# Attention-phase filler: the engine and pace of the weight splits, and an earlier schedule and new buffer placement for the LRU activations

A Trainium2 kernel in Tile, reviewed for correctness before it was run.

## The reference

~~~python
import jax, jax.numpy as jnp
from jax import lax
import numpy as np
D_MODEL = 1024
BATCH = 1
SEQ = 512
DEPTH = 1
N_HEADS = 16
HEAD_DIM = 64
N_KV = 4
HPG = N_HEADS // N_KV
ATTN_DIM = N_HEADS * HEAD_DIM
KV_DIM = N_KV * HEAD_DIM
CMP_BLOCK = 32
CMP_STRIDE = 16
CMP_HIDDEN = 256
SEL_BLOCK = 64
N_SEL = 16
WINDOW = 512
Q_BLOCK = 128
FORCE_BONUS = 1e4
LRU_WIDTH = 1024
LRU_BLOCKS = 16
LRU_BW = LRU_WIDTH // LRU_BLOCKS
CONV_W = 4
LRU_C = 8.0
D_FF = -(-8 * D_MODEL // 768) * 256
IN_DIM = ATTN_DIM + 6 * KV_DIM + 3 * N_HEADS + 2 * LRU_WIDTH + 2 * D_MODEL
EPS = 1e-6
kernel_name = "hybrid_nsa_rglru_gated_block"
def _rmsnorm(x, g):
    xf = x.astype(jnp.float32)
    y = xf * lax.rsqrt(jnp.mean(xf * xf, axis=-1, keepdims=True) + EPS)
    return (y * g.astype(jnp.float32)).astype(x.dtype)
def _masked_softmax(s, mask):
    s = jnp.where(mask, s.astype(jnp.float32), -1e30)
    m = jnp.max(s, axis=-1, keepdims=True)
    e = jnp.exp(s - m) * mask
    return e / jnp.maximum(jnp.sum(e, axis=-1, keepdims=True), 1e-30)
def _alibi_slopes():
    return np.power(2.0, -8.0 * np.arange(1, N_HEADS + 1) / N_HEADS).astype(np.float32)
def _cmp_to_sel_map(n_cmp, n_blk):
    cs = np.arange(n_cmp) * CMP_STRIDE
    ce = cs + CMP_BLOCK - 1
    bs = np.arange(n_blk) * SEL_BLOCK
    be = bs + SEL_BLOCK - 1
    return ((cs[:, None] <= be[None, :]) & (ce[:, None] >= bs[None, :])).astype(np.float32)
def _compress(kv, pos, w1, b1, w2, b2):
    B, T, G, D = kv.shape
    chunks = kv.reshape(B, T // CMP_STRIDE, CMP_STRIDE, G, D)
    blocks = jnp.concatenate([chunks[:, :-1], chunks[:, 1:]], axis=2) + pos[None, None, :, None, :]
    hid = jax.nn.gelu(jnp.einsum('bnlgd,ldf->bngf', blocks, w1) + b1)
    return jnp.einsum('bngf,fd->bngd', hid, w2) + b2
def _nsa(q, k_cmp, v_cmp, k_slc, v_slc, k_win, v_win, gates):
    B, T = q.shape[0], q.shape[1]
    n_cmp = k_cmp.shape[1]
    n_blk = T // SEL_BLOCK
    n_sel = min(N_SEL, n_blk)
    n_tok = n_sel * SEL_BLOCK
    scale = HEAD_DIM ** -0.5
    slopes = jnp.asarray(_alibi_slopes()).reshape(1, N_KV, HPG, 1, 1)
    cmp_end = jnp.arange(n_cmp) * CMP_STRIDE + CMP_BLOCK - 1
    blk_map = jnp.asarray(_cmp_to_sel_map(n_cmp, n_blk))
    kb = k_slc.reshape(B, n_blk, SEL_BLOCK, N_KV, HEAD_DIM).transpose(0, 3, 1, 2, 4)
    vb = v_slc.reshape(B, n_blk, SEL_BLOCK, N_KV, HEAD_DIM).transpose(0, 3, 1, 2, 4)
    k_pad = jnp.pad(k_win, ((0, 0), (WINDOW, 0), (0, 0), (0, 0)))
    v_pad = jnp.pad(v_win, ((0, 0), (WINDOW, 0), (0, 0), (0, 0)))
    b_ix = jnp.arange(B)[:, None, None, None]
    g_ix = jnp.arange(N_KV)[None, :, None, None]
    blk_ids = jnp.arange(n_blk)
    def block(i):
        qs = i * Q_BLOCK
        qb = lax.dynamic_slice_in_dim(q, qs, Q_BLOCK, axis=1)
        gb = lax.dynamic_slice_in_dim(gates, qs, Q_BLOCK, axis=1)
        t = qs + jnp.arange(Q_BLOCK)
        dist = (t[:, None] - cmp_end[None, :]).astype(jnp.float32)
        s = jnp.einsum('bqghd,bngd->bghqn', qb, k_cmp) * scale
        p_cmp = _masked_softmax(s - slopes * dist, dist >= 0)
        o_cmp = jnp.einsum('bghqn,bngd->bqghd', p_cmp.astype(v_cmp.dtype), v_cmp)
        imp = jnp.einsum('bghqn,nj->bgqj', p_cmp, blk_map)
        cur = (t // SEL_BLOCK)[:, None]
        forced = ((blk_ids == 0) | (blk_ids == cur) | (blk_ids == cur - 1)).astype(jnp.float32)
        valid = blk_ids[None, :] * SEL_BLOCK <= t[:, None]
        imp = jnp.where(valid, imp + FORCE_BONUS * forced, -1e30)
        _, idx = lax.top_k(imp, n_sel)
        k_sel = kb[b_ix, g_ix, idx].reshape(B, N_KV, Q_BLOCK, n_tok, HEAD_DIM)
        v_sel = vb[b_ix, g_ix, idx].reshape(B, N_KV, Q_BLOCK, n_tok, HEAD_DIM)
        s_pos = (idx[..., None] * SEL_BLOCK + jnp.arange(SEL_BLOCK)).reshape(B, N_KV, 1, Q_BLOCK, n_tok)
        dist = (t[None, None, None, :, None] - s_pos).astype(jnp.float32)
        s = jnp.einsum('bqghd,bgqmd->bghqm', qb, k_sel) * scale
        p = _masked_softmax(s - slopes * dist, dist >= 0)
        o_slc = jnp.einsum('bghqm,bgqmd->bqghd', p.astype(v_sel.dtype), v_sel)
        kw = lax.dynamic_slice_in_dim(k_pad, qs, WINDOW + Q_BLOCK, axis=1)
        vw = lax.dynamic_slice_in_dim(v_pad, qs, WINDOW + Q_BLOCK, axis=1)
        w_pos = qs - WINDOW + jnp.arange(WINDOW + Q_BLOCK)
        wd = t[:, None] - w_pos[None, :]
        wmask = (wd >= 0) & (wd < WINDOW) & (w_pos[None, :] >= 0)
        s = jnp.einsum('bqghd,bkgd->bghqk', qb, kw) * scale
        p = _masked_softmax(s - slopes * wd.astype(jnp.float32), wmask)
        o_win = jnp.einsum('bghqk,bkgd->bqghd', p.astype(vw.dtype), vw)
        o = gb[..., 0:1] * o_cmp + gb[..., 1:2] * o_slc + gb[..., 2:3] * o_win
        return o.reshape(B, Q_BLOCK, ATTN_DIM)
    out = lax.map(block, jnp.arange(T // Q_BLOCK))
    return out.transpose(1, 0, 2, 3).reshape(B, T, ATTN_DIM)
def _lin_combine(c1, c2):
    a1, b1 = c1
    a2, b2 = c2
    return a1 * a2, a2 * b1 + b2
def _rglru_branch(xb, gate, conv_w, conv_b, wa, ba, wi, bi, lam):
    B, T, W = xb.shape
    xc = lax.conv_general_dilated(xb, conv_w, window_strides=(1,), padding=[(CONV_W - 1, 0)],
                                  dimension_numbers=('NWC', 'WIO', 'NWC'),
                                  feature_group_count=LRU_WIDTH) + conv_b
    xr = xc.reshape(B, T, LRU_BLOCKS, LRU_BW)
    r = jax.nn.sigmoid(jnp.einsum('btnk,nkj->btnj', xr, wa).reshape(B, T, W) + ba)
    i = jax.nn.sigmoid(jnp.einsum('btnk,nkj->btnj', xr, wi).reshape(B, T, W) + bi)
    log_a = -LRU_C * r.astype(jnp.float32) * jax.nn.softplus(-lam.astype(jnp.float32))
    a = jnp.exp(log_a)
    b = jnp.sqrt(-jnp.expm1(2.0 * log_a)) * (i * xc).astype(jnp.float32)
    _, h = lax.associative_scan(_lin_combine, (a, b), axis=1)
    return h.astype(xb.dtype) * jax.nn.gelu(gate)
def _layer(x, norm1_g, w_in, q_norm_g, k_norm_g, cmp_pos_k, cmp_w1_k, cmp_b1_k, cmp_w2_k, cmp_b2_k,
           cmp_pos_v, cmp_w1_v, cmp_b1_v, cmp_w2_v, cmp_b2_v, conv_w, conv_b, lru_wa, lru_ba,
           lru_wi, lru_bi, lru_lambda, w_o_attn, w_o_lru, w_out, norm2_g, w_gate, w_up, w_down):
    B, T, _ = x.shape
    h = _rmsnorm(x, norm1_g)
    proj = h @ w_in
    o1 = ATTN_DIM
    o2 = o1 + 6 * KV_DIM
    o3 = o2 + 3 * N_HEADS
    o4 = o3 + LRU_WIDTH
    o5 = o4 + LRU_WIDTH
    q = _rmsnorm(proj[..., :o1].reshape(B, T, N_KV, HPG, HEAD_DIM), q_norm_g)
    kv = proj[..., o1:o2].reshape(B, T, 6, N_KV, HEAD_DIM)
    nsa_g = jax.nn.sigmoid(proj[..., o2:o3].reshape(B, T, N_KV, HPG, 3))
    lru_x = proj[..., o3:o4]
    lru_gate = proj[..., o4:o5]
    merge_g = jax.nn.sigmoid(proj[..., o5:].reshape(B, T, 2, D_MODEL))
    k_cmp = _rmsnorm(_compress(kv[:, :, 0], cmp_pos_k, cmp_w1_k, cmp_b1_k, cmp_w2_k, cmp_b2_k), k_norm_g[0])
    v_cmp = _compress(kv[:, :, 1], cmp_pos_v, cmp_w1_v, cmp_b1_v, cmp_w2_v, cmp_b2_v)
    k_slc = _rmsnorm(kv[:, :, 2], k_norm_g[1])
    k_win = _rmsnorm(kv[:, :, 4], k_norm_g[2])
    attn = _nsa(q, k_cmp, v_cmp, k_slc, kv[:, :, 3], k_win, kv[:, :, 5], nsa_g)
    lru = _rglru_branch(lru_x, lru_gate, conv_w, conv_b, lru_wa, lru_ba, lru_wi, lru_bi, lru_lambda)
    merged = merge_g[:, :, 0] * (attn @ w_o_attn) + merge_g[:, :, 1] * (lru @ w_o_lru)
    x = x + merged @ w_out
    h2 = _rmsnorm(x, norm2_g)
    return x + (jax.nn.silu(h2 @ w_gate) * (h2 @ w_up)) @ w_down
def setup_inputs(seed: int = 0) -> dict:
    key = jax.random.key(seed)
    ks = jax.random.split(key, 32)
    L = DEPTH
    nrm = lambda k, shape, fan: jax.random.normal(k, shape, jnp.float32) * (fan ** -0.5)
    small = lambda k, shape, s: jax.random.normal(k, shape, jnp.float32) * s
    u = jax.random.uniform(ks[31], (L, LRU_WIDTH), jnp.float32, minval=0.9, maxval=0.999)
    a0 = u ** (1.0 / LRU_C)
    return {
        "x": jax.random.normal(ks[0], (BATCH, SEQ, D_MODEL), jnp.float32),
        "norm1_g": 1.0 + small(ks[1], (L, D_MODEL), 0.02),
        "w_in": nrm(ks[2], (L, D_MODEL, IN_DIM), D_MODEL),
        "q_norm_g": 1.0 + small(ks[3], (L, HEAD_DIM), 0.02),
        "k_norm_g": 1.0 + small(ks[4], (L, 3, HEAD_DIM), 0.02),
        "cmp_pos_k": small(ks[5], (L, CMP_BLOCK, HEAD_DIM), 0.1),
        "cmp_w1_k": nrm(ks[6], (L, CMP_BLOCK, HEAD_DIM, CMP_HIDDEN), CMP_BLOCK * HEAD_DIM),
        "cmp_b1_k": small(ks[7], (L, CMP_HIDDEN), 0.01),
        "cmp_w2_k": nrm(ks[8], (L, CMP_HIDDEN, HEAD_DIM), CMP_HIDDEN),
        "cmp_b2_k": small(ks[9], (L, HEAD_DIM), 0.01),
        "cmp_pos_v": small(ks[10], (L, CMP_BLOCK, HEAD_DIM), 0.1),
        "cmp_w1_v": nrm(ks[11], (L, CMP_BLOCK, HEAD_DIM, CMP_HIDDEN), CMP_BLOCK * HEAD_DIM),
        "cmp_b1_v": small(ks[12], (L, CMP_HIDDEN), 0.01),
        "cmp_w2_v": nrm(ks[13], (L, CMP_HIDDEN, HEAD_DIM), CMP_HIDDEN),
        "cmp_b2_v": small(ks[14], (L, HEAD_DIM), 0.01),
        "conv_w": nrm(ks[15], (L, CONV_W, 1, LRU_WIDTH), CONV_W),
        "conv_b": small(ks[16], (L, LRU_WIDTH), 0.01),
        "lru_wa": nrm(ks[17], (L, LRU_BLOCKS, LRU_BW, LRU_BW), LRU_BW),
        "lru_ba": small(ks[18], (L, LRU_WIDTH), 0.01),
        "lru_wi": nrm(ks[19], (L, LRU_BLOCKS, LRU_BW, LRU_BW), LRU_BW),
        "lru_bi": small(ks[20], (L, LRU_WIDTH), 0.01),
        "lru_lambda": jnp.log(a0) - jnp.log1p(-a0),
        "w_o_attn": nrm(ks[21], (L, ATTN_DIM, D_MODEL), ATTN_DIM),
        "w_o_lru": nrm(ks[22], (L, LRU_WIDTH, D_MODEL), LRU_WIDTH),
        "w_out": nrm(ks[23], (L, D_MODEL, D_MODEL), D_MODEL),
        "norm2_g": 1.0 + small(ks[24], (L, D_MODEL), 0.02),
        "w_gate": nrm(ks[25], (L, D_MODEL, D_FF), D_MODEL),
        "w_up": nrm(ks[26], (L, D_MODEL, D_FF), D_MODEL),
        "w_down": nrm(ks[27], (L, D_FF, D_MODEL), D_FF),
    }
def reference(x, norm1_g, w_in, q_norm_g, k_norm_g, cmp_pos_k, cmp_w1_k, cmp_b1_k, cmp_w2_k, cmp_b2_k,
              cmp_pos_v, cmp_w1_v, cmp_b1_v, cmp_w2_v, cmp_b2_v, conv_w, conv_b, lru_wa, lru_ba,
              lru_wi, lru_bi, lru_lambda, w_o_attn, w_o_lru, w_out, norm2_g, w_gate, w_up, w_down):
    for l in range(DEPTH):
        x = _layer(x, norm1_g[l], w_in[l], q_norm_g[l], k_norm_g[l], cmp_pos_k[l], cmp_w1_k[l],
                   cmp_b1_k[l], cmp_w2_k[l], cmp_b2_k[l], cmp_pos_v[l], cmp_w1_v[l], cmp_b1_v[l],
                   cmp_w2_v[l], cmp_b2_v[l], conv_w[l], conv_b[l], lru_wa[l], lru_ba[l], lru_wi[l],
                   lru_bi[l], lru_lambda[l], w_o_attn[l], w_o_lru[l], w_out[l], norm2_g[l],
                   w_gate[l], w_up[l], w_down[l])
    return x
_drawn_inputs = setup_inputs
def setup_inputs(seed=0):
    import zlib
    import numpy as np
    out = dict(_drawn_inputs(seed))
    spreads = {}
    factors = {'norm1_g': 5.719,
     'q_norm_g': 8.0,
     'k_norm_g': 8.0,
     'cmp_pos_k': 8.0,
     'cmp_b1_k': 57.091,
     'cmp_b2_k': 64.0,
     'cmp_pos_v': 22.065,
     'cmp_b1_v': 179.682,
     'cmp_b2_v': 64.0,
     'conv_b': 3.329,
     'lru_ba': 45.109,
     'lru_bi': 39.948,
     'norm2_g': 12.508}
    for name, (base, spread) in spreads.items():
        noise = np.random.default_rng([zlib.crc32(name.encode()), seed]).standard_normal(out[name].shape)
        drawn = base * np.exp(spread * noise) if base else spread * noise
        out[name] = __import__('jax').numpy.asarray(drawn.astype(out[name].dtype))
    for name, factor in factors.items():
        out[name] = (out[name] * factor).astype(out[name].dtype)
    return out
~~~

## The kernel before

This version passed the check below.

Parts that the change does not touch are left out, as marked.

~~~python
import math
from contextlib import ExitStack
import concourse.bass as bass
import concourse.tile as tile
from concourse import mybir
from concourse._compat import with_exitstack
from concourse.masks import make_identity
F32 = mybir.dt.float32
F32R = mybir.dt.float32r
I32 = mybir.dt.int32
AF = mybir.ActivationFunctionType
OP = mybir.AluOpType
AX = mybir.AxisListType
PSUM = bass.MemoryType.PSUM
DRAM = bass.MemoryType.DRAM
P = 128
T = 512
D = 1024
NT = T // P
KT = D // P
NH = 16
NKV = 4
HD = 64
FF = 2816
FT = FF // P
NCMP = 31
BIG = 1e32
TAIL = 16.0
FILL_RATE = 2.55
EPS = 1e-6
C_LRUX = 2608
C_LRUG = 3632
C_MERGE = 4656
V_N1, V_N2, V_CW, V_CB, V_BA, V_BI, V_LAM, V_QG, V_KG, V_PK, V_PV = (
    0, 8, 16, 48, 56, 64, 72, 80, 81, 84, 100)
NVEC = 116
# ... lines 37 to 40 left out
K_COLS = ((1536, 1792), (2048, 2304))
V_COLS = ((1792, 2048),)
VG_COLS = ((2304, 2608),)
N_EARLY = 6
def w1_after(c):
    return [c] if c < 4 else [2 * c - 4, 2 * c - 3]
def weight_chunks():
    L = []
# ... lines 49 to 71 left out
def chunk_cols(key):
    if key[0] == "cols":
        return key[4] * sum(b - a for a, b in key[2])
    return 256 if key[0] == "w2" else 1024
@with_exitstack
def hybrid_block_kernel(ctx: ExitStack, tc: tile.TileContext, x: bass.AP, wpk: bass.AP,
                        vecs: bass.AP, rows: bass.AP, out: bass.AP):
    nc = tc.nc
    act, dve, pool, pe = nc.scalar, nc.vector, nc.gpsimd, nc.tensor
    ctx.enter_context(tc.manual_schedule())
    def open_pool(**kw):
        es = ExitStack()
        return es.enter_context(tc.tile_pool(reuse_waits="tile", **kw)), es
# ... lines 85 to 88 left out
    dram = ctx.enter_context(tc.tile_pool(name="spill", bufs=1, space=DRAM))
    hpool, _ = open_pool(name="hpool", bufs=16)
    ctx.enter_context(_)
    keys = weight_chunks()
# ... lines 93 to 96 left out
    class Weights:
        def __init__(self):
            self.loaded, self.cut_, self.used, self.stop = 0, 0, 0, len(keys)
            self.raw, self.parts = {}, {}
        def stage(self, pools, raws, los):
            self.pools, self.raws, self.los = pools, raws, los
        def load(self, upto):
            while self.loaded <= min(upto, len(keys) - 1):
                i = self.loaded
                n = chunk_cols(keys[i])
                raw = self.raws[i % len(self.raws)].tile([P, 1024], F32, tag="raw", name="raw", bufs=2)
# ... lines 108 to 111 left out
        def cut_steps(self, upto, on_hi=None, on_lo=None, n_steps=1):
            while self.cut_ <= min(upto, self.stop - 1):
# ... lines 114 to 117 left out
                if keys[i][0] == "w2":
                    hi, lo = [self.pools[1].tile([P, n], F32R, tag=m, name=m, bufs=1) for m in ("w2h", "w2l")]
                else:
                    hi = pool_.tile([P, 1024], F32R, tag="hi", name="whi")[:, :n]
                    lo = pool_.tile([P, 1024], F32R, tag="lo", name="wlo")[:, :n]
# ... lines 123 to 143 left out
    W = Weights()
# ... lines 145 to 156 left out
    def rsqrt_col(y, ss, scale, pool_, v0=None, w0=-0.5 * EPS):
        w = pool_.tile([P, 1], F32, tag="rcw", name="rcw")
        a = pool_.tile([P, 1], F32, tag="rca", name="rca")
        act.activation(a, ss, AF.Sqrt, bias=eps if v0 is None else v0, scale=scale)
        dve.tensor_scalar(w, ss, -0.5 * scale, w0, op0=OP.mult, op1=OP.add)
        dve.reciprocal(y, a)
        dve.tensor_scalar(a, y, y, w, op0=OP.mult, op1=OP.mult)
        dve.tensor_scalar(y, a, 1.5, y, op0=OP.add, op1=OP.mult)
    def rsqrt(y, ss, scale, n, pool_):
        v = pool_.tile([P, n], F32, tag="rsv", name="rsv")
        a = pool_.tile([P, n], F32, tag="rsa", name="rsa")
# ... lines 168 to 173 left out
    def square_sum(src, dump, pool_):
        ss = pool_.tile([P, 1], F32, tag="nss", name="nss")
# ... lines 176 to 178 left out
    PS = {"dense": 4, "s": 2, "t": 2}
    def bank(tag):
        return ps.tile([P, 512], F32, tag=tag, name="ps_" + tag, bufs=PS[tag])
    lru, lru_es = open_pool(name="lru", bufs=1)
    stage2, _ = open_pool(name="stage2", bufs=2, side="right")
    ctx.enter_context(_)
    stage, stage_es = open_pool(name="stage", bufs=3, side="right")
    five = (stage2, stage, stage, stage2, stage)
    W.stage(five, (stage2,), (dve,))
    xa, xa_es = open_pool(name="xa", bufs=2, side="right")
    xs = [xa.tile([P, D], F32, tag="x", name="xt", bufs=4) for _ in range(NT)]
    vec = const.tile([P, NVEC], F32, name="vec")
# ... lines 191 to 200 left out
    ident = const.tile([P, P], F32, name="ident")
    make_identity(nc, ident)
    tail = const.tile([P, 1], F32, name="tail")
    pool.memset(tail, -TAIL)
    eps = const.tile([P, 1], F32, name="eps")
    pool.memset(eps, EPS)
    warm = const.tile([P, 1], F32, name="warm")
    act.activation(warm, eps, AF.Sqrt)
    qg = const.tile([P, 1], F32, name="qg")
    c8 = const.tile([P, 8], F32, name="c8")
    c4 = const.tile([P, 8], F32, name="c4")
    hT = [(hpool.tile([P, T], F32R, tag="h", name="hth"), hpool.tile([P, T], F32R, tag="h", name="htl"))
          for _ in range(KT)]
    xn = lru.tile([P, NT, D], F32, tag="m", name="xn")
    def norm1_rows(t):
        y = xa.tile([P, 1], F32, tag="nsy", name="nsy")
        rsqrt_col(y, square_sum(xs[t], xn[:, t, :], xa), 1.0 / D, xa)
        dve.tensor_scalar(xn[:, t, :], xs[t], y, None, op0=OP.mult)
    def norm1_t(h):
        sl = slice(2 * h * P, 2 * h * P + 2 * P)
        for k in range(KT):
            pt = bank("t" if k % 2 else "s")[:, :2 * P]
            for j in range(2):
                pe.transpose(pt[:, j * P:(j + 1) * P], xn[:, 2 * h + j, k * P:(k + 1) * P], ident)
            split_scaled(hT[k][0][:, sl], hT[k][1][:, sl], pt, vec[:, V_N1 + k:V_N1 + k + 1])
    def mm_cm(acc, w, acts, sl=slice(0, T), between=None):
        wh, wl = w
        for k in range(KT):
            if between and k == KT // 2:
                between()
            mm3(acc[:, sl], (wh[:, k, :], wl[:, k, :]), [m[:, sl] for m in acts[k]], k == 0, k == KT - 1)
# ... lines 232 to 236 left out
    lru_d = dram.tile([8, P, T], F32, name="lru_d")
    mg_d = dram.tile([16, P, T], F32, name="mg_d")
    gg = lru.tile([P, 8, T], F32, tag="gg", name="gg")
    av = lru.tile([P, 8, T], F32, tag="a", name="av")
    mv = lru.tile([P, 8, T], F32, tag="m", name="mv")
    tv = lru.tile([P, 8, T], F32, tag="ti", name="tv")
    def lt(dtype=F32, n=T):
        return lru.tile([P, 516], dtype, tag="lt", name="lt", bufs=9)[:, :n]
    def lru_consts():
        dve.tensor_scalar(qg, vec[:, V_QG:V_QG + 1], HD ** -0.5, None, op0=OP.mult)
        lam = vec[:, V_LAM:V_LAM + 8]
        e, s, s2, pz = [const.tile([P, 8], F32, name=f"lam{i}") for i in range(4)]
# ... lines 249 to 265 left out
    dm = const.tile([P, 512], F32, name="dm")
    cd = const.tile([P, NT, 32], F32, name="cd")
    valid = const.tile([P, NT], F32, name="valid")
    live = {}
    def lru_conv(c, acc):
        xb, xc = lt(n=T + 3), lt()
        pool.memset(xb[:, 0:3], 0.0)
        act.copy(xb[:, 3:T + 3], acc)
        cw = [vec[:, V_CW + 8 * j + c:V_CW + 8 * j + c + 1] for j in range(4)]
# ... lines 275 to 288 left out
    def lru_coeffs(c):
# ... lines 290 to 295 left out
        act.activation(i, pi, AF.Sigmoid, bias=vec[:, V_BI + c:V_BI + c + 1])
        pool.tensor_scalar(nd, t_, 0.25, -0.25, op0=OP.mult, op1=OP.add)
        pool.tensor_scalar(e1, e1, math.exp(TAIL), 1.0, op0=OP.mult, op1=OP.add)
        dve.tensor_tensor(out=tv[:, c, :], in0=i, in1=xc, op=OP.mult)
        dve.tensor_tensor(out=nd, in0=e1, in1=nd, op=OP.mult)
# ... lines 301 to 303 left out
    def lru_scan(c):
        pool.tensor_tensor(out=tv[:, c, :], in0=tv[:, c, :], in1=mv[:, c, :], op=OP.mult)
        hs = live[c] = lt()
        dve.tensor_tensor_scan(hs, av[:, c, :], tv[:, c, :], 0.0, op0=OP.mult, op1=OP.add)
    def lru_out(c):
        lr = lt()
        pool.tensor_tensor(out=lr, in0=live.pop(c), in1=gg[:, c, :], op=OP.mult)
        nc.sync.dma_start(lru_d[c], lr)
    lo_half, hi_half = slice(0, 2 * P), slice(2 * P, T)
    acc3 = [bank("dense") for _ in range(3)]
    norm1_rows(0)
    norm1_rows(1)
    W.cut(0, on_lo=pool)
    norm1_t(0)
    first = [W.get(cm("w_in", C_LRUG), KT, ahead=0)]
# ... lines 319 to 323 left out
    consts = lru_consts()
    next(consts)
    first.append(W.get(cm("w_in", C_LRUG + P), KT, ahead=0))
    for a, w in zip(acc3, first):
# ... lines 328 to 341 left out
    for c in range(2, 8):
# ... lines 343 to 349 left out
        if c == 3:
            pool.iota(dm, pattern=[[-1, 512]], base=384, channel_multiplier=1,
                      allow_small_or_imprecise_dtypes=True)
            pool.iota(cd, pattern=[[P, NT], [-16, 32]], base=-31, channel_multiplier=1,
                      allow_small_or_imprecise_dtypes=True)
            pool.tensor_scalar(valid, cd[:, :, 0], 0.0, None, op0=OP.is_ge)
            for d in (dm, cd.rearrange("p t n -> p (t n)")):
                far = lt(n=d.shape[1])
                pool.tensor_scalar(far, d, 0.0, BIG, op0=OP.is_lt, op1=OP.mult)
                pool.tensor_tensor(out=d, in0=d, in1=far, op=OP.add)
    xa_es.close()
    bc, bc_es = open_pool(name="bc", bufs=2, side="right")
    bc2, bc2_es = open_pool(name="bc2", bufs=2, side="right")
    kvp = bc2.tile([P, 2, NKV, 256], F32, name="kvp", bufs=1)
    rowt = bc.tile([P, 640], F32, name="rowt", bufs=1)
# ... lines 365 to 382 left out
    def merge_gate(c, pool_, acc, **kw):
        mt = pool_.tile([P, T], F32, tag="mt", name="mt", **kw)
        act.activation(mt, acc, AF.Tanh, scale=0.5)
        nc.sync.dma_start(mg_d[c], mt)
    shifted = bc2.tile([P, 8, NKV, 32], F32, name="shifted", bufs=1)
    pool.memset(shifted[:, :, :, NCMP:], 0.0)
    blk = {}
    def blocks_add(kv, v):
        pos = vec[:, (V_PK, V_PV)[kv] + 8 * v:(V_PK, V_PV)[kv] + 8 * v + 8]
        pool.tensor_tensor(out=shifted[:, :, :, :NCMP],
                           in0=kvp[:, kv].rearrange("p g (n j) -> p j g n", j=8)[:, :, :, v:v + NCMP],
                           in1=pos[:, :, None, None].to_broadcast([P, 8, NKV, NCMP]), op=OP.add)
    def blocks_split(kv, v):
        blk[kv, v] = hi, lo = [bc2.tile([P, 8, P], F32R, tag="blk" + m, name="blk" + m) for m in "hl"]
        split(hi, lo, shifted.rearrange("p j g n -> p j (g n)"))
    def hidden_gelu(kv, hid):
        hx = hxt[:, 256 * kv:256 * kv + 256]
        hu = bc.tile([P, 256], F32, tag="hu", name="hu", bufs=1)
# ... lines 401 to 407 left out
    def hidden_t(hx):
# ... lines 409 to 411 left out
        hh = bc.tile([P, 256], F32R, tag="hh", name="hh", bufs=1)
        hl = bc.tile([P, 256], F32R, tag="hl", name="hl", bufs=1)
        split_scaled(hh, hl, pt, 0.5)
        return hh, hl
    def second_layer(kv, hp):
# ... lines 417 to 419 left out
        kc = bc.tile([P, HD], F32, tag="kc", name="kc")
        dve.tensor_tensor(out=kc, in0=pc, in1=rowt[:, 512 + HD * kv:512 + HD * (kv + 1)], op=OP.add)
        return kc
    def cmp_keys(kc):
        sq = bc.tile([P, HD], F32, tag="kcs", name="kcs", bufs=1)
        y = bc.tile([P, 1], F32, tag="nsy", name="nsy")
        rsqrt_col(y, square_sum(kc, sq, bc), 1.0 / HD, bc)
        kc2 = bc.tile([P, 256], F32, tag="hu", name="kc2", bufs=1)[:, :P]
# ... lines 428 to 436 left out
    def cmp_values(kc):
        vc = bc.tile([P, P], F32R, tag="vc", name="vc", bufs=1)
        split(vc[:, :HD], vc[:, HD:], kc)
        return vc
    def cmp_values_place(vc):
        for h in range(NH):
            g_, i_ = divmod(h, 4)
            pool.tensor_copy(vcx[32 * i_:32 * i_ + 32, h, :], f(vc[32 * g_:32 * g_ + 32, :]))
    hid = [None, None]
    blocks_add(0, 0)
# ... lines 447 to 455 left out
    for c in range(N_EARLY):
# ... lines 457 to 464 left out
        for n in w1_after(c):
# ... lines 466 to 469 left out
            for jj in range(4):
                mm3(hid[kv], [m[:, 4 * (n % 2) + jj, :] for m in blk[kv, cc // 2]],
                    [w[:, jj, :] for w in (wh, wl)], cc == 0 and jj == 0, cc == 3 and jj == 3)
        W.cut(W.used + 1)
        W.load(W.used + 3)
# ... lines 475 to 487 left out
        if c == 5:
            merge_gate(5, bc2, acc, bufs=1)
            hxt = bc.tile([P, 512], F32, tag="hx", name="hx", bufs=1)
# ... lines 491 to 494 left out
            vst = vpool.tile([P, 2, NT, NKV, P], F32R, name="vst")
            vcx = vpool.tile([P, NH, P], F32R, name="vcx")
            kpad = [vpool.tile([P, 96 + NKV * P], F32R, name=f"kpad{i}") for i in range(2)]
            gates = vpool.tile([P, NT, 48], F32, name="gates")
            gcmp = vpool.tile([P, NT, NH], F32, name="gcmp")
            for m in (vcx, *kpad):
                pool.memset(f(m), 0.0)
    bc2_es.close()
    qpool, q_es = open_pool(name="qpool", bufs=16)
# ... lines 504 to 506 left out
    def square_rows(src):
        ss = bt.tile([P, NT, 8], F32, tag="hss", name="hss")
        for t in range(NT):
            sq = bc.tile([P, 512], F32, tag="hx", name="sq", bufs=1)
            act.activation(sq, src[:, t, :], AF.Square)
            dve.tensor_reduce(ss[:, t, :], sq.rearrange("p (h d) -> p h d", d=HD), AX.X, OP.add)
        box["ss"] = ss
    def scale_rows(src):
        y = bt.tile([P, NT * 8], F32, tag="hsy", name="hsy")
        rsqrt(y, box["ss"].rearrange("p t h -> p (t h)"), 1.0 / HD, NT * 8, bt)
        for t in range(NT):
            v = src[:, t, :].rearrange("p (h d) -> p h d", d=HD)
# ... lines 519 to 526 left out
    def key_stacks(kn, c):
# ... lines 528 to 532 left out
        for i in range(2):
            g = 2 * gp2 + i
            if g not in kst:
                kst[g] = [kpool.tile([P, 2, T], F32R, tag="k", name="k" + m) for m in "hl"]
            stacks.append([m[:, br, :] for m in kst[g]])
        for (_, kl), (_, other) in zip(stacks, rows_):
            pool.memset(f(kl[other]), 0.0)
        for (kh, _), (r, _) in zip(stacks, rows_):
            act.activation(kh[r], pt[r], AF.Copy, scale=gain[r])
# ... lines 542 to 545 left out
    def query_stacks(qn, c, h0):
        pt = pair_transpose(qn, c)
        todo = []
        for p0 in (0, HD):
# ... lines 550 to 552 left out
            q = qst[h] = qpool.tile([P, T], F32R, tag="q", name="q")
# ... lines 554 to 556 left out
            dve.scalar_tensor_tensor(q[other], pt[src], qg[src], f(q[r]), op0=OP.mult, op1=OP.subtract)
    def value_stacks(br, t, acc):
        src = acc[:, :256].rearrange("p (g d) -> p g d", d=HD)
        split(vst[:, br, t, :, :HD], vst[:, br, t, :, HD:], src)
    cycle = ["dense"] * 4 + ["s"] * 2
    n_acc = 0
    def proj_tm(ranges, step, n, between):
        nonlocal n_acc
        accs = []
        for _ in range(NT):
            accs.append(bank(cycle[n_acc % 6])[:, :n])
            n_acc += 1
        k = 0
        for c, key in enumerate(tm_keys(ranges, step)):
            w = W.get(key, key[4], ahead=2)
            for t, acc in enumerate(accs):
                for kk in range(key[4]):
                    mm3(acc, [m[:, t * P:(t + 1) * P] for m in hT[k + kk]], [m[:, kk, :] for m in w],
                        k + kk == 0, k + kk == KT - 1)
            k += key[4]
            between(c)
        return accs
    W.stage(five, (stage2,), (pool, dve))
    W.stop = keys.index(cm("w_in", C_MERGE + P * N_EARLY))
    kn, qn0 = [bt.tile([P, NT, 512], F32, tag="big", name="kqn") for _ in range(2)]
    box = {}
    def between_k(c):
        if c == 1:
            box["h"] = hidden_t(hxs[0])
        elif c == 2:
            box["k"] = cmp_keys(second_layer(0, box["h"]))
            box["h"] = hidden_t(hxs[1])
        elif c == 3:
            cmp_keys_t(box["k"])
            box["v"] = cmp_values(second_layer(1, box["h"]))
    def between_q(src, stacks):
        def between(c):
            (square_rows, scale_rows, lambda _: stacks(0, 2), lambda _: None)[c](src)
        return between
    def keys_in(*cs):
        for c in cs:
            key_stacks(kn, c)
    def queries_in(*cs):
        for c in cs:
            query_stacks(qn0, c, 0)
    def hold(dst, accs):
        for t, acc in enumerate(accs):
            act.copy(dst[:, t, :], acc)
    hold(kn, proj_tm(K_COLS, 2, 512, between_k))
    hold(qn0, proj_tm(((0, 512),), 2, 512, between_q(kn, keys_in)))
    keys_in(1, 3)
    qn1 = bt.tile([P, NT, 512], F32, tag="big", name="kqn")
    hold(qn1, proj_tm(((512, 1024),), 2, 512, between_q(qn0, queries_in)))
    queries_in(1, 3)
    square_rows(qn1)
    W.stage(five, (stage2,), (dve,))
    def between_vg(c):
        if c == 0:
            scale_rows(qn1)
        if c == 2:
            assert W.cut_ == W.used, (W.cut_, W.used)
            W.stop = len(keys)
            W.stage((stage2,), (stage2,), (dve,))
            W.cut(W.used)
            W.load(W.used + 2)
        for k in ((), (0, 1), ())[c]:
            query_stacks(qn1, k, 8)
    accs = proj_tm(V_COLS, 4, 256, lambda c: cmp_values_place(box["v"]) if c == 0 else None)
    for t, acc in enumerate(accs):
        value_stacks(0, t, acc)
    accs = proj_tm(VG_COLS, 3, 304, between_vg)
    for t, acc in enumerate(accs):
        act.activation(gates[:, t, :], acc[:, 256:304], AF.Tanh, scale=0.5)
        value_stacks(1, t, acc)
    for k in (2, 3):
        query_stacks(qn1, k, 8)
    dve.tensor_scalar(gates, gates, 0.5, 0.5, op0=OP.mult, op1=OP.add)
    dve.tensor_tensor(out=gcmp, in0=gates[:, :, 0:48:3], in1=valid[:, :, None].to_broadcast([P, NT, NH]),
                      op=OP.mult)
    bt_es.close()
    bc_es.close()
    stage_es.close()
    ps_es.close()
    at, at_es = open_pool(name="attn", bufs=2, side="right")
    ps, ps_es = open_pool(name="ps_attn", bufs=1, space=PSUM)
    PS.clear()
    PS.update(dense=2, s=2, t=2, pv=2)
    slopes = [2.0 ** (-8.0 * (h + 1) / NH) for h in range(NH)]
    aT, pcx, bias, accs, probs, stat, pvs, pts = {}, {}, {}, {}, {}, {}, {}, {}
    cstate = {}
    def head_bias(h):
        bias[h] = at.tile([P, 512], F32, tag="bias", name="bias")
        pool.tensor_scalar(bias[h], dm, -slopes[h], 1.0, op0=OP.mult, op1=OP.mult)
    def cmp_scores(g):
        acc = bank("s")
        for i in range(4):
            for j in range(2):
                pe.matmul(acc, lhsT=kpad[j][:, P * g + 96 - 32 * i:P * g + 224 - 32 * i], rhs=qst[4 * g + i],
                          start=i == 0 and j == 0, stop=i == 3 and j == 1)
        cstate[g] = acc
    def cmp_scores_copy(g):
        acc = cstate[g]
        sT = at.tile([P, T], F32, tag="sT", name="sT", bufs=1)
        act.copy(sT, acc)
        cstate[g] = sT
    def cmp_scores_t(g):
        sT = cstate[g]
        pt = bank("t")
        for t in range(NT):
            pe.transpose(pt[:, t * P:(t + 1) * P], sT[:, t * P:(t + 1) * P], ident)
        cstate[g] = pt
    def cmp_bias(g):
        pt = cstate[g].rearrange("p (t i n) -> p t i n", i=4, n=32)
        sc = at.tile([P, 16, 32], F32, tag="sT", name="sc", bufs=1)
        st = at.tile([P, 3, 16], F32, tag="cst", name="cst")
        sq = sc.rearrange("p (t i) n -> p t i n", i=4)
        for i in range(4):
            dve.scalar_tensor_tensor(sq[:, :, i, :], cd, -slopes[4 * g + i], pt[:, :, i, :],
                                     op0=OP.mult, op1=OP.add)
        cstate[g] = (sc, st)
    def cmp_max(g):
        sc, st = cstate[g]
        dve.tensor_reduce(st[:, 0, :], sc, AX.X, OP.max)
    def cmp_sub(g):
        sc, st = cstate[g]
        pool.tensor_tensor(out=sc, in0=sc, in1=st[:, 0, :, None].to_broadcast([P, 16, 32]), op=OP.subtract)
    def cmp_exp(g):
        sc, _ = cstate[g]
# ... lines 685 to 695 left out
    def cmp_scale(g):
        sc, st = cstate[g]
        pool.tensor_tensor(out=sc, in0=sc, in1=st[:, 2, :, None].to_broadcast([P, 16, 32]), op=OP.mult)
    def cmp_probs_t(g):
        sc, _ = cstate.pop(g)
# ... lines 701 to 705 left out
    def cmp_probs_hi(g):
        pt = cstate[g]
        pch = at.tile([P, T], F32R, tag="pch", name="pch", bufs=2)
        act.copy(pch, pt)
        cstate[g] = (pt, pch)
    def cmp_probs_lo(g):
        pt, pch = cstate.pop(g)
        pcl = at.tile([P, T], F32R, tag="pcl", name="pcl", bufs=2)
        dve.tensor_tensor(out=pcl, in0=pt, in1=f(pch), op=OP.subtract)
        pcx[g] = (pch, pcl)
    def scores(h, br, t):
        n = P * (t + 1)
        both = 2 * n <= 512
        if both and br:
            return
        acc = bank("s")
        lq = qst[h][:, t * P:(t + 1) * P]
        out = acc[:, :2 * n].rearrange("p (b n) -> p b n", b=2) if both else acc[:, :n]
        for j, m in enumerate(kst[h // 4]):
            pe.matmul(out, lhsT=lq, rhs=m[:, :, :n] if both else m[:, br, :n], start=j == 0, stop=j == 1)
        for b in range(2) if both else (br,):
            accs[h, b, t] = out[:, b, :] if both else out
    def row_max(h, br, t):
        if br == 0 and t == NT - 1:
            stat[h] = at.tile([P, 2, 2, NT], F32, tag="st", name="st", bufs=3)
        p = probs[h, br, t] = at.tile([P, P * (t + 1)], F32, tag=f"p{t}", name=f"p{t}", bufs=4 if t else 3)
# ... lines 732 to 737 left out
    def normalize(h):
# ... lines 739 to 741 left out
        for br in range(2):
            c = 3 * h + 1 + br
            for t in range(NT):
                p = probs[h, br, t]
                pool.tensor_scalar(p, p, stat[h][:, 1, br, t:t + 1], gates[:, t, c:c + 1], op0=OP.mult, op1=OP.mult)
    GROUPS = [[(0, 0)], [(0, 1), (0, 3)], [(1, 0)], [(1, 1), (1, 3)], [(0, 2), (1, 2)]]
    def probs_t(h, gi):
        pt = bank("t")
        o_ = 0
        for br, k in GROUPS[gi]:
            for t in range(k, NT):
                pe.transpose(pt[:, o_:o_ + P], probs[h, br, t][:, k * P:(k + 1) * P], ident)
                o_ += P
        pts[h, gi] = [pt]
    def probs_hi(h, gi):
        ph = at.tile([P, T], F32R, tag="pth", name="pth", bufs=3)
        act.copy(ph, pts[h, gi][0])
        pts[h, gi].append(ph)
    def probs_lo(h, gi):
        pt, ph = pts[h, gi]
        pl = at.tile([P, T], F32R, tag="ptl", name="ptl", bufs=3)
        dve.tensor_tensor(out=pl, in0=pt, in1=f(ph), op=OP.subtract)
        pts[h, gi] = (ph, pl)
    def values_cmp(h):
        pvs[h] = bank("pv")
        pch, pcl = pcx[h // 4]
        pe.matmul(pvs[h], lhsT=vcx[:, h, :], rhs=pch, start=True, stop=False)
        pe.matmul(pvs[h], lhsT=vcx[:, h, :], rhs=pcl, start=False, stop=False)
    def values(h, gi):
        ph, pl = pts.pop((h, gi))
        o_ = 0
        for si, (br, k) in enumerate(GROUPS[gi]):
            w = T - k * P
            lv = vst[:, br, k, h // 4, :]
            pe.matmul(pvs[h][:, k * P:], lhsT=lv, rhs=ph[:, o_:o_ + w], start=False, stop=False)
            pe.matmul(pvs[h][:, k * P:], lhsT=lv, rhs=pl[:, o_:o_ + w], start=False,
                      stop=gi == 4 and si == 1)
            o_ += w
    def combine_a(h):
        if h % 2 == 0:
            cstate["o"] = at.tile([P, T], F32, tag="ot", name="ot", bufs=1)
        r = slice(HD * (h % 2), HD * (h % 2) + HD)
        act.copy(cstate["o"][r], pvs[h][HD:])
    def combine_b(h):
        ot = cstate["o"]
        r = slice(HD * (h % 2), HD * (h % 2) + HD)
        dve.tensor_tensor(out=ot[r], in0=pvs.pop(h)[:HD], in1=ot[r], op=OP.add)
        if h % 2:
            ah = qpool.tile([P, T], F32R, tag="q", name="ah")
            al = qpool.tile([P, T], F32R, tag="q", name="al")
            pool.tensor_copy(ah, ot)
            pool.tensor_tensor(out=al, in0=ot, in1=f(ah), op=OP.subtract)
            aT[h // 2] = (ah, al)
    ml = []
    def gate_tile(c, **kw):
        mt = at.tile([P, T], F32, name="mt", **kw)
        nc.sync.dma_start(mt, mg_d[c])
        return mt
    lT = []
    lraw = {}
    later = []
    box["lru"] = 0
    def do_later():
        while later:
            later.pop(0)()
        if len(lT) < box["lru"] and len(lT) in lraw:
            lru_split(len(lT))
    def lru_load(k):
        lraw[k] = at.tile([P, T], F32, tag="lr", name="lraw")
        nc.sync.dma_start(lraw[k], lru_d[k])
    def lru_split(k):
        if k < 3:
            both = kpool.tile([P, 2, T], F32R, tag="k", name="lhl")
            hi, lo = both[:, 0, :], both[:, 1, :]
        else:
            hi, lo = [hpool.tile([P, T], F32R, tag="h", name="l" + m) for m in "hl"]
        raw = lraw.pop(k)
        act.copy(hi, raw)
        lT.append((hi, lo))
        def rest():
            dve.tensor_tensor(out=lo, in0=raw, in1=f(hi), op=OP.subtract)
            if k + 2 < KT:
                lru_load(k + 2)
        later.append(rest)
    def fill_tile(key, acts, on_k=None):
        w = W.get(key, KT, ahead=0)
        box["cuts"] = W.cut_steps(W.used, n_steps=4)
        acc = bank("dense")
        for k in range(KT):
            if on_k:
                on_k(k)
            while len(acts) <= k:
                yield
            for _ in mm3_steps(acc, (w[0][:, k, :], w[1][:, k, :]), acts[k], k == 0, k == KT - 1):
                yield
        for _ in box["cuts"]:
            pass
        return acc
    def filler():
        for c in range(N_EARLY, 16):
            def on_k(k):
                if c == 15 and k in (2, 3):
                    lru_load(k - 2)
                elif c == 15 and k == 4:
                    box["lru"] = 3
            acc = yield from fill_tile(cm("w_in", C_MERGE + P * c), hT, on_k)
            later.append(lambda c=c, acc=acc: merge_gate(c, at, acc, bufs=1))
        box["lru"] = KT
        for c in range(8):
            def on_k(k):
                if k == 6:
                    box["m"] = gate_tile(8 + c, tag="mt", bufs=1)
            acc = yield from fill_tile(cm("w_o_lru", P * c), lT, on_k)
            if c == 6:
                box["u"] = kpool.tile([P, 2, T], F32, tag="k", name="u2")
            u = hpool.tile([P, T], F32, tag="h", name="u") if c < 6 else box["u"][:, c - 6, :]
            later.append(lambda u=u, m=box["m"], acc=acc: dve.scalar_tensor_tensor(u, m, 1.0, acc, op0=OP.add, op1=OP.mult))
            ml.append(u)
    def mm3_steps(acc, a, b, start, stop):
        for i, (l, r) in enumerate(((0, 0), (0, 1), (1, 0))):
            pe.matmul(acc, lhsT=a[l], rhs=b[r], start=start and i == 0, stop=stop and i == 2)
            yield
    fill = filler()
    owed = 0.0
    box["cuts"] = iter(())
    def fill_up(n):
        nonlocal owed
        owed += n
        while owed >= 1:
            owed -= 1
            next(fill, None)
    CMP_AT = {1: cmp_scores, 2: cmp_scores_copy, 3: cmp_scores_t, 4: cmp_bias, 5: cmp_max, 6: cmp_sub,
              8: cmp_exp, 9: cmp_sum, 10: cmp_gate, 11: cmp_scale, 15: cmp_probs_t, 16: cmp_probs_hi,
              17: cmp_probs_lo}
    order = [(h, br, t) for h in range(NH) for t in reversed(range(NT)) for br in range(2)]
    head_bias(0)
    fill_up(14)
    for step in CMP_AT.values():
        step(0)
        do_later()
        fill_up(5)
    scores(*order[0])
    lag = None
    pend = []
    for n in range(8 * NH + 10):
        H, j = divmod(n, 8)
        h = H - 1
        if n + 1 < len(order):
            scores(*order[n + 1])
        if H < NH:
            row_max(*order[n])
        if j == 0 and 0 < H <= NH:
            normalize(H - 1)
        if lag is not None:
            probs_lo(*lag)
            lag = None
        if j == 3 and H > 1:
            combine_b(H - 2)
        new = j - 3 if 0 <= h < NH and j >= 3 else None
        if new is not None:
            probs_t(h, new)
            lag = (h, new)
        g, cj = divmod(n - 16, 32)
        if 0 <= g < 3 and cj in CMP_AT:
            CMP_AT[cj](g + 1)
        if H < NH:
            exponent(*order[n])
            if j == 3 and H + 1 < NH:
                head_bias(H + 1)
        if new is not None:
            probs_hi(*lag)
        next(box["cuts"], None)
        if j == 2 and H > 1:
            combine_a(H - 2)
        do_later()
        fill_up(FILL_RATE)
        if new is not None:
            pend.append((n + 2, h, new))
        while pend and pend[0][0] <= n:
            _, h_, g_ = pend.pop(0)
            if g_ == 0:
                values_cmp(h_)
            values(h_, g_)
    combine_a(NH - 1)
    combine_b(NH - 1)
    for _ in fill:
        do_later()
    do_later()
    mT = []
    for c in range(8):
        mt = gate_tile(c, tag="lr")
        acc = proj_cm(cm("w_o_attn", P * c), [aT[k] for k in range(8)], tag="s", ahead=1)
        dve.scalar_tensor_tensor(mt, mt, 1.0, acc, op0=OP.add, op1=OP.mult)
        dve.tensor_tensor(out=mt, in0=mt, in1=ml[c], op=OP.add)
        hi = hpool.tile([P, T], F32R, tag="h", name="mh")
        lo = hpool.tile([P, T], F32R, tag="h", name="ml")
        split_scaled(hi, lo, mt, 0.5)
        mT.append((hi, lo))
    at_es.close()
    q_es.close()
    k_es.close()
    v_es.close()
    ps_es.close()
    def late_pool(**kw):
        p_, es = open_pool(**kw)
        ctx.enter_context(es)
        return p_
    stage3 = late_pool(name="stage3", bufs=3, side="right")
    x2p = late_pool(name="x2p", bufs=1)
    h2p = late_pool(name="h2p", bufs=1)
    gp = late_pool(name="gp", bufs=28)
    fp = late_pool(name="fp", bufs=2, side="right")
    ps = late_pool(name="ps_ffn", bufs=8, space=PSUM)
    PS.clear()
    PS.update(b=8)
    W.stage((stage2, stage3, stage3, stage2, stage3), (stage2, stage3), (dve,))
    x2 = x2p.tile([P, NT, D], F32, name="x2")
    for t in range(NT):
        nc.sync.dma_start(x2[:, t, :], x[t * P:(t + 1) * P, :])
    def wkey(name, h, c):
        return cols(name, ((512 * h, 512 * h + 512),), 2 * c, 2)
    h2q = [[h2p.tile([P, 4, T], F32R, name=f"h2{m}{b}") for m in "hl"] for b in range(2)]
    h2T = [[m[:, k % 4, :] for m in h2q[k // 4]] for k in range(KT)]
    xn2, sums = {}, {}
    halves = (slice(0, 512), slice(512, D))
    gain2 = [gp.tile([P, 512], F32, tag="g", name="gain2") for _ in halves]
    for sl, g in zip(halves, gain2):
        nc.sync.dma_start(g, rows[:, 640 + sl.start:640 + sl.stop])
    def norm2_sums(t):
        xn2[t] = [gp.tile([P, 512], F32, tag="g", name="xn2") for _ in halves]
        ss, v0, w0 = [fp.tile([P, 2], F32, tag="n" + m, name="n" + m, bufs=2) for m in "svw"]
        for h, sl in enumerate(halves):
            dve.tensor_tensor(out=x2[:, t, sl], in0=x2[:, t, sl], in1=acc[t][h], op=OP.add)
            act.activation(fp.tile([P, T], F32, tag="sg", name="sq"), x2[:, t, sl], AF.Square,
                           accum_out=ss[:, h:h + 1])
            pool.tensor_tensor(out=xn2[t][h], in0=x2[:, t, sl], in1=gain2[h], op=OP.mult)
        dve.tensor_scalar(v0[:, :1], ss[:, :1], 1.0 / D, EPS, op0=OP.mult, op1=OP.add)
        dve.tensor_scalar(w0[:, :1], v0[:, :1], -0.5, None, op0=OP.mult)
        sums[t] = (ss[:, 1:], v0[:, :1], w0[:, :1])
    def norm2_scale(t):
        ss, v0, w0 = sums[t]
        y = fp.tile([P, 1], F32, tag="nsy", name="nsy")
        rsqrt_col(y, ss, 1.0 / D, fp, v0, w0)
        act.activation(xn2[t][0], xn2[t][0], AF.Copy, scale=y)
        dve.tensor_scalar(xn2[t][1], xn2[t][1], y, None, op0=OP.mult)
    def norm2_t(t):
        for b in range(2):
            pt = bank("b")
            for kk in range(4):
                pe.transpose(pt[:, kk * P:(kk + 1) * P], xn2[t][b][:, kk * P:(kk + 1) * P], ident)
            split(*[m[:, :, t * P:(t + 1) * P] for m in h2q[b]], pt.rearrange("p (k n) -> p k n", n=P))
# ... lines 993 to 1004 left out
    for t in range(NT):
        for k in range(late):
            if t == 3 and k == late - 1:
                norm2_t(1)
            out_mm(t, KT - late + k, ws[k])
        if t == 3:
            W.cut(W.used + 2, on_lo=pool)
        if t:
            norm2_scale(t - 1)
# ... lines 1014 to 1021 left out
    for n, i in units[:early]:
        w.append(W.get(cm(n, P * i), KT, ahead=0))
        acc.append(bank("b"))
        mm_cm(acc[-1], w[-1], h2T, lo_half, between=(lambda: norm2_t(len(w))) if len(w) > 1 else None)
    gate_acc = None
    for n, (name, i) in enumerate(units):
        if n < early:
            a = acc[n]
            mm_cm(a, w[n], h2T, hi_half)
            W.cut(W.used)
        else:
            a = bank("b")
            mm_cm(a, W.get(cm(name, P * i), KT, ahead=2), h2T)
# ... lines 1035 to 1037 left out
        sg = fp.tile([P, T], F32, tag="sg", name="sg")
        act.activation(sg, gate_acc, AF.Silu)
        dve.tensor_tensor(out=sg, in0=sg, in1=a, op=OP.mult)
        pool_, tag = (gp, "g") if i < 14 else (hpool, "h")
        hi = pool_.tile([P, T], F32R, tag=tag, name="gh")
        lo = pool_.tile([P, T], F32R, tag=tag, name="gl")
        split(hi, lo, sg)
        gT.append((hi, lo))
    for h in range(2):
# ... lines 1047 to 1050 left out
        for c in range(FT // 2):
            wh, wl = W.get(wkey("w_down", h, c), 2, ahead=2)
            last = c == FT // 2 - 1
            order = [(kk, i) for i in range(len(tiles)) for kk in range(2)] if last else \
                    [(kk, i) for kk in range(2) for i in range(len(tiles))]
            for kk, i in order:
# ... lines 1057 to 1060 left out
        for (t, n0, n1), a in zip(tiles, acc):
            if n0 == 0:
                o_ = fp.tile([P, 512], F32, tag="o", name="o", bufs=3)
# ... lines 1064 to 1066 left out
def _pack(inputs):
# ... lines 1068 to 1071 left out
    for key in weight_chunks():
        if key[0] == "cols":
# ... lines 1074 to 1076 left out
            parts.append(m.reshape(nk, P, -1).transpose(1, 0, 2))
        elif key[0] == "diag":
            m = np.zeros((P, 8, P), np.float32)
            for b in range(16):
                r = HD * (b % 2)
                m[r:r + HD, b // 2, r:r + HD] = w[key[1]][b]
            parts.append(m)
        elif key[0] == "w1":
            m = w[key[1]].reshape(16, P, 256)[4 * key[2]:4 * key[2] + 4]
            parts.append(m.transpose(1, 0, 2))
        else:
            m = np.stack([w["cmp_w2_" + s].reshape(2, P, HD) for s in "kv"])
            parts.append(m.transpose(2, 0, 1, 3))
# ... lines 1090 to 1104 left out
def kernel(**inputs):
# ... lines 1106 to 1110 left out
    for name, a in _pack(inputs).items():
        arrays[f"in_{name}_dram"] = a
        args.append(nc.dram_tensor(f"in_{name}_dram", a.shape, mybir.dt.from_np(a.dtype),
                                   kind="ExternalInput").ap())
    args.append(nc.dram_tensor("out_0_dram", (T, D), F32, kind="ExternalOutput").ap())
# ... lines 1116 to 1120 left out
~~~

## The change

The change moves work off the Vector engine and out of a burst while the attention loop runs. The low halves of the filler weights are computed on GpSimd during attention, and a second cut step is issued on odd iterations. The LRU activations start to load during merge tile 14, where pairs 0 and 1 are also split; pairs 2 to 7 are split during merge tile 15, each one taking over `hT` buffers as the last projection finishes with them, so that `w_o_lru` starts with its inputs ready. To fit, one LRU pair moves from `kpool` to `hpool`, and two of the `u` results move from `hpool` to `kpool`.

~~~diff
--- before.py
+++ after.py
@@ -615,9 +615,9 @@
             scale_rows(qn1)
         if c == 2:
             assert W.cut_ == W.used, (W.cut_, W.used)
             W.stop = len(keys)
-            W.stage((stage2,), (stage2,), (dve,))
+            W.stage((stage2,), (stage2,), (pool,))
             W.cut(W.used)
             W.load(W.used + 2)
         for k in ((), (0, 1), ())[c]:
             query_stacks(qn1, k, 8)
@@ -809,9 +809,9 @@
     def lru_load(k):
         lraw[k] = at.tile([P, T], F32, tag="lr", name="lraw")
         nc.sync.dma_start(lraw[k], lru_d[k])
     def lru_split(k):
-        if k < 3:
+        if k < 2:
             both = kpool.tile([P, 2, T], F32R, tag="k", name="lhl")
             hi, lo = both[:, 0, :], both[:, 1, :]
         else:
             hi, lo = [hpool.tile([P, T], F32R, tag="h", name="l" + m) for m in "hl"]
@@ -839,23 +839,25 @@
         return acc
     def filler():
         for c in range(N_EARLY, 16):
             def on_k(k):
-                if c == 15 and k in (2, 3):
-                    lru_load(k - 2)
-                elif c == 15 and k == 4:
-                    box["lru"] = 3
+                if c == 14 and k in (0, 1):
+                    lru_load(k)
+                elif c == 14 and k == 3:
+                    box["lru"] = 2
+                elif c == 15 and k > 1:
+                    box["lru"] = 2 + k
             acc = yield from fill_tile(cm("w_in", C_MERGE + P * c), hT, on_k)
             later.append(lambda c=c, acc=acc: merge_gate(c, at, acc, bufs=1))
         box["lru"] = KT
         for c in range(8):
             def on_k(k):
                 if k == 6:
                     box["m"] = gate_tile(8 + c, tag="mt", bufs=1)
             acc = yield from fill_tile(cm("w_o_lru", P * c), lT, on_k)
-            if c == 6:
+            if c in (4, 6):
                 box["u"] = kpool.tile([P, 2, T], F32, tag="k", name="u2")
-            u = hpool.tile([P, T], F32, tag="h", name="u") if c < 6 else box["u"][:, c - 6, :]
+            u = hpool.tile([P, T], F32, tag="h", name="u") if c < 4 else box["u"][:, c % 2, :]
             later.append(lambda u=u, m=box["m"], acc=acc: dve.scalar_tensor_tensor(u, m, 1.0, acc, op0=OP.add, op1=OP.mult))
             ml.append(u)
     def mm3_steps(acc, a, b, start, stop):
         for i, (l, r) in enumerate(((0, 0), (0, 1), (1, 0))):
@@ -910,8 +912,10 @@
                 head_bias(H + 1)
         if new is not None:
             probs_hi(*lag)
         next(box["cuts"], None)
+        if j % 2:
+            next(box["cuts"], None)
         if j == 2 and H > 1:
             combine_a(H - 2)
         do_later()
         fill_up(FILL_RATE)
@@ -926,8 +930,9 @@
     combine_b(NH - 1)
     for _ in fill:
         do_later()
     do_later()
+    W.stage((stage2,), (stage2,), (dve,))
     mT = []
     for c in range(8):
         mt = gate_tile(c, tag="lr")
         acc = proj_cm(cm("w_o_attn", P * c), [aT[k] for k in range(8)], tag="s", ahead=1)
~~~

## The check

The check is the build for the chip, then a run in the instruction-level simulator with its race detector on. The run must end, and the outputs must be finite and agree with the reference within bounds. The ways it can end:

A. it passes
B. a data race: two accesses to the same memory (SBUF, PSUM or DRAM) that nothing orders, a PSUM bank conflict among them
C. a semaphore race: a wait that different increments can meet, or an increment or clear that is not ordered with a wait and can change what the wait sees
D. deadlock or hang: instructions wait on each other for ever, whether the build finds the cycle, the simulator stops, or the run times out
E. NaN or inf turns up in an output or on the way
F. wrong values: finite, but they differ from the reference by more than the check allows
G. a read of memory that was never written or still holds another tile's data, or an access out of bounds
H. the build refuses the kernel: no space, an operand or instruction that the hardware rules do not allow, or a check of the builder such as low-precision accumulation
I. the chip stops the program with an error

## The review, before the run

The main risk is slot reuse: a split may ask for an `hpool` or `kpool` slot whose old tile still has readers later in program order.

**`hpool`, 16 slots, all held by `hT`.**
- `lru_split(m)` for m ≥ 2 needs two slots, so it needs `hT[m-2]` finished.
- `box["lru"] = 2 + k` is set in `on_k(k)` of c = 15, after the third matmul of k-1 has been emitted. It permits splits up to m = k+1, which need `hT[k-1]`. The two match exactly.
- c = 15 is the last reader of `hT`. The ScalarE write then waits only on PE work already emitted.
- At k = 7 the limit becomes 9, but `len(lT) in lraw` stops at 8, because `lru_load(k + 2)` is guarded by `k + 2 < KT`.
- Totals: six pairs (12) plus four `u` tiles make 16; before it was 10 + 6.
- The `mh`/`ml` tiles need 16. Twelve come from `lT`, dead after the last `w_o_lru` tile. The last four are `ml[0..3]`, read at c = 0..3 and needed at c = 6, 7.

**`kpool`.**
- Before the loop the filler has run 14 + 13·5 = 79 steps, then 2.55 per iteration.
- c = 14, k = 3 is entered on call 202, at n = 48. Splits 0 and 1 follow at n = 49 and 50.
- The two tiles of `kst[0]` were last read by `scores` of head 3, at n = 29, so two slots are free.
- In the old code the third `kpool` split came at n = 61, just when `kst[1]` is last read. The new placement has more slack.
- The two `u2` tiles are first written after n = 110, when `kst[1]` and `kst[2]` are dead. `c % 2` gives 0, 1, 0, 1 for c = 4..7, with a new tile at 4 and 6.

**Reading `lT` before its low half exists.** This place deserves the least trust. `lT.append((hi, lo))` happens at the split, but `rest` writes `lo` only in the next `do_later`, and the filler runs in between.
- The limit reaches 4 at n = 56, so split 2 falls at n = 57, and the rest follow one per iteration. Limits 5 to 8 arrive in time or within an iteration. Split 7 falls at about n = 62, and its `rest` at n = 63 comes before that iteration's `fill_up`.
- `w_o_lru` begins on call 241, (241 − 79)/2.55 = 63.5, so n = 63. All eight pairs are written by then.
- A slip of one iteration is also harmless: the filler consumes about 0.85 k per iteration and starts at k = 0.

**`lr` tag, 2 buffers.** Loads 0 and 1 are issued in c = 14. Each later load is issued inside `rest`, after the subtract that frees the slot two back. `lru_d` was filled long before.

**Weight cuts.**
- `cut_steps` is created after `W.get` of the current tile, so the next key's slots belonged to the previous tile, whose matmuls are all emitted.
- The extra `next(box["cuts"], None)` only advances work that the drain at the end of `fill_tile` would do. One key is cut per generator, and an exhausted one returns `None`.
- Both new `W.stage` calls keep the same pools and raw pools; only `los` changes. The last cut is drained before the switch back to `dve`.

**GpSimd legality.** The skill's PSUM page says GpSimd cannot reach PSUM. The cut works on `raw`, `hi` and `lo`, all SBUF. The old kernel already ran this on GpSimd through `on_lo=pool` and `(pool, dve)`.

**Deadlock.** Each new wait points to an instruction emitted earlier. In-order ScalarE, GpSimd and DMA queues can stall here but cannot form a cycle.

**PSUM, numerics, shapes.** Banks, accumulation flags and matmul order are unchanged. The subtraction is the same on either engine. `u2` has the size of the other `k` tiles.

The hidden body of `cut_steps` is the remaining unknown.

A 0.91, B 0.01, C 0.01, D 0.03, E 0.005, F 0.01, G 0.01, H 0.01, I 0.005

Forecast: A.

## The result

The version passed the check. It also gave the right result on a Trainium2 chip.

## An earlier try

An earlier version of this change deadlocked:

~~~text
DeadlockException: Deadlock detected!
Tile lhl_3899 (needed by I-3900, InstTensorCopy from kernel.py::819) is waiting for a slot of tag 'k' of pool 'kpool' (bufs=8); all of that tag's slots are held by kh_2105, kh_2167, kh_2169, kl_2106, kl_2168, kl_2170, lhl_3848, lhl_3870.
Tile lraw_3922 (needed by I-3923, InstDMACopy from kernel.py::811) is waiting for a slot of tag 'lr' of pool 'attn' (bufs=2); all of that tag's slots are held by lraw_3868, lraw_3897.
Tile ps_t_3954 (needed by I-3955, InstMatmult from kernel.py::753) is waiting for a slot of tag 't' of pool 'ps_attn' (bufs=2); all of that tag's slots are held by ps_t_3907, ps_t_3934.
If the tiles on a line above must be live at the same time, raise bufs= for their tag or give some of them another tag.
  line 1121, in kernel: with _tile.TileContext(nc) as tc:
~~~

From that version to this one:

~~~diff
--- before.py
+++ after.py
@@ -804,19 +804,19 @@
     def do_later():
         while later:
             later.pop(0)()
         if len(lT) < box["lru"] and len(lT) in lraw:
             lru_split(len(lT))
     def lru_load(k):
         lraw[k] = at.tile([P, T], F32, tag="lr", name="lraw")
         nc.sync.dma_start(lraw[k], lru_d[k])
     def lru_split(k):
-        if k < 3:
+        if k < 2:
             both = kpool.tile([P, 2, T], F32R, tag="k", name="lhl")
             hi, lo = both[:, 0, :], both[:, 1, :]
         else:
             hi, lo = [hpool.tile([P, T], F32R, tag="h", name="l" + m) for m in "hl"]
         raw = lraw.pop(k)
         act.copy(hi, raw)
         lT.append((hi, lo))
         def rest():
             dve.tensor_tensor(out=lo, in0=raw, in1=f(hi), op=OP.subtract)
@@ -837,32 +837,32 @@
         for _ in box["cuts"]:
             pass
         return acc
     def filler():
         for c in range(N_EARLY, 16):
             def on_k(k):
                 if c == 14 and k in (0, 1):
                     lru_load(k)
                 elif c == 14 and k == 3:
-                    box["lru"] = 3
+                    box["lru"] = 2
                 elif c == 15 and k > 1:
                     box["lru"] = 2 + k
             acc = yield from fill_tile(cm("w_in", C_MERGE + P * c), hT, on_k)
             later.append(lambda c=c, acc=acc: merge_gate(c, at, acc, bufs=1))
         box["lru"] = KT
         for c in range(8):
             def on_k(k):
                 if k == 6:
                     box["m"] = gate_tile(8 + c, tag="mt", bufs=1)
             acc = yield from fill_tile(cm("w_o_lru", P * c), lT, on_k)
-            if c == 6:
+            if c in (4, 6):
                 box["u"] = kpool.tile([P, 2, T], F32, tag="k", name="u2")
-            u = hpool.tile([P, T], F32, tag="h", name="u") if c < 6 else box["u"][:, c - 6, :]
+            u = hpool.tile([P, T], F32, tag="h", name="u") if c < 4 else box["u"][:, c % 2, :]
             later.append(lambda u=u, m=box["m"], acc=acc: dve.scalar_tensor_tensor(u, m, 1.0, acc, op0=OP.add, op1=OP.mult))
             ml.append(u)
     def mm3_steps(acc, a, b, start, stop):
         for i, (l, r) in enumerate(((0, 0), (0, 1), (1, 0))):
             pe.matmul(acc, lhsT=a[l], rhs=b[r], start=start and i == 0, stop=stop and i == 2)
             yield
     fill = filler()
     owed = 0.0
     box["cuts"] = iter(())
~~~

## Which parts matter

Each of these was run through the same check:

- the change without its part at lines 619 to 619 (from `W.stage((stage2,), (stage2,), (dve,))`) of the kernel before: passed the check
- the change without its part at lines 813 to 813 (from `if k < 3:`) of the kernel before: deadlocked ("DeadlockException: Deadlock detected! / Tile lraw_4051 (needed by I-4052, InstDMACopy from kernel.py::811) is waiting for a slot of tag 'lr' of pool 'attn' (bufs=2); all of that tag's slots are held by lraw_3868, lraw_3897. / Tile lhl_4031 (needed by I-4032, InstTensorCopy from kernel.py::819) is waiting for a slot of tag 'k' of pool 'kpool' (bufs=8); all of that tag's slots are held by kh_2105, kh_2167, kh_2169, kl_2106, kl_2168, kl_2170, lhl_3848, lhl_3870.")
- the change without its part at lines 843 to 846 (from `if c == 15 and k in (2, 3):`) of the kernel before: passed the check

## Why

**Third split and `kpool`.** This place decides the outcome. Tag `k` has 8 slots, all filled by the four `kst` pairs.

- The filler runs 14 + 13·5 = 79 steps before the loop and 2.55 per trip after that.
- `elif c == 14 and k == 3:` is reached on call 202, at n = 48. Splits 0 and 1 follow at n = 49 and 50.
- The last real `scores` of head 3 is emitted at n = 29, so `kst[0]` has given back two slots. The last of head 7, which frees `kst[1]`, is emitted at n = 61.

Two splits fit and a third does not. `if k < 2:` sends split 2 to `hpool`.

**The earlier try.** It kept `if k < 3:` and set the limit to 3 at tile 14.

- In code order, split 2's `act.copy(hi, raw)` stands at n = 51, ten trips before the last read of `kst[1]`.
- The message lists two `lhl` tiles and six key tiles as holders. Only three `lhl` tiles exist in that version, so `lhl_3899` is k = 2.
- The copy waits for a key slot that the `scores` at n = 61 would release.
- On ScalarE the `probs_hi` copies of n = 52 and 53 stand behind that copy, so their two `t` banks stay held.
- The transpose at n = 54 then finds no bank, which fits the `ps_t_3954` line. On TensorE it stands before the `scores` at n = 61, and that closes the cycle.
- The `lraw_3922` line is a consequence: `rest` of split 2 loads raw 4 into the buffer that the stuck copy still has to read.

**The run with `if k < 3:` put back** also deadlocked, with the same eight holders. The limit becomes 4 at n = 56, so split 2 stands at n = 57, still before n = 61. The `t` banks do not close this cycle by count. `rest`'s subtract blocks VectorE at n = 58, but the readers of the `s` banks are partly in lines left out, so the last link is not traced.

**Why the kernel before passed.** There the limit became 3 at n = 58, so split 2 came at n = 61. The head-7 `scores` is emitted at the top of that same trip. There was no trip to spare.

**`hpool`, 16 slots.** `box["lru"] = 2 + k` permits split k + 1 at most, which needs `hT[k-1]`. Tile 15 is the last reader of `hT`, and its matmuls for k − 1 are already emitted. Six pairs plus four `u` tiles make 16. Keeping `c < 6` for `u` beside `k < 2` would need 18 (not run).

**`u2` in `kpool`.** The first `u2` is written after call 360, past n = 110. `kst[1]` and `kst[2]` were last read at n = 61 and 93.

**Low halves.** `lT.append((hi, lo))` comes one trip before `rest` writes `lo`. Split 7 falls at n = 62 and its `rest` at n = 63, before that trip's `fill_up`, where `w_o_lru` starts on call 241.

**What was not needed.** With `(dve,)` kept, the kernel passed. With the old start in tile 15 kept, it passed too. GpSimd and the early start both pass in the full version, but neither is what makes the check pass.

**Not settled.** The extra `next(box["cuts"], None)`, the `u` placement and the return to `dve` after the loop were never left out alone. The body of `cut_steps` is not printed. How far the order of `lo` could slip was not run.

## On a chip

The printed result says that the version also gave the right values on a Trainium2 chip, so correctness there rests on that run. Whether the change is faster is shown by nothing above. The Trainium skill's SBUF page says that a VectorE instruction with two SBUF inputs contends with a GpSimd instruction that reads SBUF, so moving the cuts to GpSimd may cost time.

## The review in hindsight

The review forecast the pass correctly. The step that decided it was the `kpool` count: `kst[0]` "last read by `scores` of head 3, at n = 29, so two slots are free", set beside splits 0 and 1 at n = 49 and 50. The second was the `hpool` rule that split k + 1 needs `hT[k-1]`, which the new limit matches. It also saw that the old third split came at n = 61, "just when `kst[1]` is last read".

One flaw is real. It wrote "This place deserves the least trust" of `lo` being read before `rest` writes it. Both deadlocked runs broke at the third `kpool` split instead. The review had n = 57 for split 2 and n = 61 for `kst[1]`, but did not put them together to say that `if k < 2:` is what the earlier timing depends on. It wrote only that the new placement "has more slack".

## What to carry to other kernels

When a buffer's first write is moved earlier in a manually ordered kernel, count the slots at the new trip, because a placement that fitted at the old trip may have had no slack. Put the first write and the last read that frees its slot in code order: if the write comes first on an in-order engine, later work behind it may be what frees the slot. When tiles move from one pool to another, recount both pools.
